# A change to a kernel

A Trainium2 kernel in raw Bass. Each change is traced through the code before it is run; then its result is given, and at the end why.

## The inputs

From the reference program:

~~~python
D_MODEL = 1024
BATCH = 1
SEQ = 2048
DEPTH = 1
CTX_LEN = 256
GRID_W = 64
EXPAND = 2
MIX_WIDTH = EXPAND * D_MODEL
HGRN_WIDTH = MIX_WIDTH // 2
FOURIER_WIDTH = MIX_WIDTH - HGRN_WIDTH
HGRN_HEAD_DIM = 128
HGRN_HEADS = HGRN_WIDTH // HGRN_HEAD_DIM
FOURIER_GROUPS = 4
FOURIER_GROUP_DIM = FOURIER_WIDTH // FOURIER_GROUPS
IN_WIDTH = 5 * HGRN_WIDTH + 2 * FOURIER_WIDTH
CHUNK = 32
POS_BASE = 10000.0
EPS = 1e-6
F_MIN = 1e-6
kernel_name = "hybrid_hgrn2_fnet_prefix"
F32 = jnp.float32
_drawn_inputs = setup_inputs
def setup_inputs(seed: int = 0) -> dict:
    key = jax.random.key(seed)
    ks = jax.random.split(key, 14)
    d = D_MODEL
    nrm = lambda k, s: jax.random.normal(k, s, dtype=F32)
    return {
        "x": nrm(ks[0], (BATCH, SEQ, d)),
        "c": nrm(ks[1], (BATCH, d)),
        "ctx": nrm(ks[2], (BATCH, CTX_LEN, d)),
        "c_ctx": nrm(ks[3], (d,)),
        "norm_w": 1.0 + 0.02 * nrm(ks[4], (DEPTH, d)),
        "w_ada": 0.5 * d ** -0.5 * nrm(ks[5], (DEPTH, d, 3 * d)),
        "b_ada": 0.01 * nrm(ks[6], (DEPTH, 3 * d)),
        "w_in": d ** -0.5 * nrm(ks[7], (DEPTH, d, IN_WIDTH)),
        "lower_bounds": 1.0 + 0.1 * nrm(ks[8], (2, DEPTH, HGRN_WIDTH)),
        "hgrn_norm_w": 1.0 + 0.02 * nrm(ks[9], (DEPTH, HGRN_WIDTH)),
        "w_fourier": FOURIER_GROUP_DIM ** -0.5 * nrm(ks[10], (DEPTH, FOURIER_GROUPS, FOURIER_GROUP_DIM, FOURIER_GROUP_DIM)),
        "b_fourier": 0.01 * nrm(ks[11], (DEPTH, FOURIER_WIDTH)),
        "w_out": MIX_WIDTH ** -0.5 * nrm(ks[12], (DEPTH, MIX_WIDTH, d)),
        "final_norm_w": 1.0 + 0.02 * nrm(ks[13], (d,)),
    }
def setup_inputs(seed=0):
    import zlib
    import numpy as np
    out = dict(_drawn_inputs(seed))
    spreads = {}
    factors = {'ctx': 51.148,
     'c_ctx': 64.0,
     'norm_w': 8.0,
     'b_ada': 8.0,
     'hgrn_norm_w': 27.864,
     'b_fourier': 51.017,
     'final_norm_w': 7.815}
    for name, (base, spread) in spreads.items():
        noise = np.random.default_rng([zlib.crc32(name.encode()), seed]).standard_normal(out[name].shape)
        drawn = base * np.exp(spread * noise) if base else spread * noise
        out[name] = __import__('jax').numpy.asarray(drawn.astype(out[name].dtype))
    for name, factor in factors.items():
        out[name] = (out[name] * factor).astype(out[name].dtype)
    return out
~~~

## The kernel

This version passes the check below. Parts that the changes do not touch are left out, as marked.

~~~python
from contextlib import ExitStack
from dataclasses import dataclass
import concourse.bass as bass
import numpy as np
from concourse import mybir
from concourse.alu_op_type import AluOpType as ALU
F32 = mybir.dt.float32
F32R = mybir.dt.float32r
U8 = mybir.dt.uint8
ACT = mybir.ActivationFunctionType
AX = mybir.AxisListType
P = 128
# ... lines 13 to 20 left out
FC = 256
# ... lines 22 to 30 left out
DMA = 16
# ... lines 32 to 35 left out
def wait_count(engine, sem, n):
    if n > 0:
        engine.wait_ge(sem, n)
# ... lines 39 to 65 left out
PIECES = {
# ... lines 67 to 70 left out
    "wave": (COL_U, ACT.Copy, 1.0),
# ... lines 72 to 77 left out
KB = 1024
WORK = 78 * KB
HALF_LINE = 64
# ... lines 81 to 100 left out
def front(nc, block, r, work, bank, x_rows, ctx_rows, w_ada, w_in, conds, b_ada, b_ada_cols, norm_w_cols, bounds_cols, row_codes, col_code, masks_in,
# ... lines 102 to 183 left out
    FUNC = (ACT.Copy, ACT.Silu)
# ... lines 185 to 398 left out
    def _(act):
# ... lines 400 to 408 left out
        def copy_row(i):
            act.wait_ge(row_done, i + 1)
            nc.scalar.activation(rows_sc[i][:], ps_row[i], ACT.Copy).then_inc(rows_copied, 1)
# ... lines 412 to 434 left out
        def evacuate_context_value(n):
            n_fill = fill_of(0, n, KT)
            act.wait_ge(product, n_fill + 1)
            nc.scalar.activation(v_ctx[:, :, n * W:(n + 1) * W], bank[n_fill % 4][:].rearrange("p (u w) -> p u w", u=2),
                                 ACT.Copy).then_inc(evacuated, 1)
# ... lines 440 to 453 left out
        def copy_key_t(h):
# ... lines 455 to 457 left out
            nc.scalar.activation(key_t[:], ps_kt, ACT.Copy).then_inc(key_t_copied, 1)
        def leave_state(h):
# ... lines 460 to 462 left out
            nc.scalar.activation(state[:], ps_s, ACT.Copy).then_inc(s_copied, 1)
# ... lines 464 to 719 left out
def heads(nc, block, r, front_room, work, bank, handed, w_in, one_minus_lb, ident, masks, h_hi, h_lo, states, value_rows, scratch, o_rows):
# ... lines 721 to 732 left out
    HC, VALUES, QUERY_W, RAW, GATE_W, OUT_ROWS, LITTLE = (work + i * KB for i in (60, 44, 28, 0, 8, 24, 76))
# ... lines 734 to 777 left out
        both = ap.rearrange(f"{lead} (n two b) -> {lead} n two b", two=2, b=size)
# ... lines 779 to 789 left out
        both = ap.rearrange(f"{lead} (n two b) -> {lead} n two b", two=2, b=MID)
# ... lines 791 to 976 left out
    def _(act):
        def split_high(h, j):
# ... lines 979 to 981 left out
            nc.scalar.activation(hi[PIECE_SLOT[j]][:], raw[:], ACT.Copy).then_inc(hi_done, 1)
# ... lines 983 to 1002 left out
        def step(h, g, last):
# ... lines 1004 to 1006 left out
            for d in range(2):
                wait_count(act, product[d], PROD * n + KEYS_T)
                nc.scalar.activation(key_t[d][:], ps[d][0][:], ACT.Copy).then_inc(key_t_copied[d], 1)
# ... lines 1010 to 1012 left out
            for d in range(2):
# ... lines 1014 to 1018 left out
                nc.scalar.activation(o[d][:], ps[d][2][:], ACT.Copy).then_inc(o_copied[d], 1)
# ... lines 1020 to 1182 left out
def tail(nc, block, r, heads_room, base, bank, left, ident, tables_in, chan_in, sign_cols_in, sign_row_in, w_fourier, b_cols_in, wave, gate_f, y_f,
         x_rows, row_codes, col_code, w_out, o_rows, gate_rows_a, gate_row, hgrn_cols_in, final_norm_w, out_rows):
    CC = FC // P
    H = D // 2
    F_FIRST = 6
    FOLD, SMALL_W, TAB = 0, 64 * KB + HALF_LINE, 80 * KB + 2 * HALF_LINE
    PARTS, ROWS, LITTLE = 144 * KB + 2 * HALF_LINE, 176 * KB + 3 * HALF_LINE, 204 * KB + 3 * HALF_LINE
# ... lines 1190 to 1203 left out
    cw_hi, cw_lo = (at(n, [P, 2, CC, FC], SMALL_W + HALF_LINE + (8 + 4 * i) * KB, F32R) for i, n in enumerate(("cw_hi", "cw_lo")))
# ... lines 1205 to 1210 left out
    mid_hi, mid_lo = (at(n, [1, FC], LITTLE + i * KB, F32R) for i, n in enumerate(("mid_hi", "mid_lo")))
# ... lines 1212 to 1233 left out
    ps_p, ps_w = ([bank[i + j][:].rearrange("p (t n) -> p t n", t=2) for j in range(2)] for i in (4, 6))
# ... lines 1235 to 1239 left out
    u_here, chan_here, small_here = sems("u_here", "chan_here", "small_here")
# ... lines 1241 to 1246 left out
    cw_done, cw_copied, cw_hi_done, cw_lo_done, mid_done, mid_hi_done, mid_lo_done = sems(
        "cw_done", "cw_copied", "cw_hi_done", "cw_lo_done", "mid_done", "mid_hi_done", "mid_lo_done")
    p_done, p_hi_done, p_lo_done = sems("p_done", "p_hi_done", "p_lo_done")
    y_done, sine_copied, combined, top_done, top_copied, y_gated = sems("y_done", "sine_copied", "combined", "top_done", "top_copied", "y_gated")
# ... lines 1251 to 1263 left out
    small = ((raw_sign, sign_cols_in), (raw_sign_row, sign_row_in[:, 0:2]), (b_cols, b_cols_in))
# ... lines 1265 to 1284 left out
    def _(pool):
# ... lines 1286 to 1293 left out
        pool.wait_ge(mid_done, FG)
# ... lines 1295 to 1307 left out
    def _(sp):
# ... lines 1309 to 1350 left out
        for dst, src in small:
            sp.dma_start(dst[:], src).then_inc(small_here, DMA)
# ... lines 1353 to 1372 left out
        sp.wait_ge(top_done, 2 * FG)
# ... lines 1374 to 1404 left out
    def _(v):
# ... lines 1406 to 1411 left out
        def fold_again(n, a):
            src, op = once[a // 2], (ALU.add, ALU.subtract, ALU.subtract, ALU.add)[a]
            if a == 0:
                half, out = halves[:, :, 0:QUART + 1], array(u, a)
                nc.vector.tensor_tensor(half[:, :, 0:QUART], src[:, :, 0:QUART], src[:, :, HALF:QUART:-1], op)
                nc.vector.tensor_copy(half[:, :, QUART:QUART + 1], src[:, :, QUART:QUART + 1]).then_inc(half_done, 1)
                v.wait_ge(half_done, 2 * n + 1)
                nc.vector.tensor_tensor(out[:, :, 0:EIGHTH], half[:, :, 0:EIGHTH], half[:, :, QUART:EIGHTH:-1], ALU.add)
                nc.vector.tensor_tensor(out[:, :, EIGHTH:QUART], half[:, :, 0:EIGHTH], half[:, :, QUART:EIGHTH:-1], ALU.subtract)
                nc.vector.tensor_copy(mid_in[:], half[:, :, EIGHTH:EIGHTH + 1]).then_inc(fold_done, 1)
                return
            if a == 2:
                half, out = halves[:, :, HALF:HALF + QUART + 1], array(u, a)
                nc.vector.tensor_tensor(half, src[:, :, 0:QUART + 1], src[:, :, HALF:QUART - 1:-1], op).then_inc(half_done, 1)
                v.wait_ge(half_done, 2 * n + 2)
                nc.vector.tensor_tensor(out[:, :, 0:EIGHTH], half[:, :, 0:EIGHTH], half[:, :, QUART:EIGHTH:-1], ALU.subtract)
                nc.vector.tensor_copy(out[:, :, EIGHTH:EIGHTH + 1], half[:, :, EIGHTH:EIGHTH + 1])
                nc.vector.tensor_tensor(out[:, :, EIGHTH + 1:QUART], half[:, :, 1:EIGHTH], half[:, :, QUART - 1:EIGHTH:-1],
                                        ALU.add).then_inc(fold_done, 1)
                return
            nc.vector.tensor_tensor(array(u, a), src[:, :, 0:QUART], src[:, :, HALF:QUART:-1], op).then_inc(fold_done, 1)
            if a == 3:
                v.wait_ge(fold_done, 5 * n + 4)
                nc.vector.tensor_copy(u[:, :, 3 * QUART:3 * QUART + 1], once[1][:, :, QUART:QUART + 1]).then_inc(fold_done, 1)
        def split_fold_low(n, a):
            v.wait_ge(fold_hi_done, 4 * n + a + 1)
            nc.vector.tensor_tensor(array(fold_lo, a), array(u, a), array(fold_hi, a).bitcast(F32), ALU.subtract).then_inc(fold_lo_done, 1)
# ... lines 1439 to 1442 left out
        def split_cw_low(n, i):
            v.wait_ge(cw_hi_done, 2 * n + i + 1)
            nc.vector.tensor_tensor(cw_lo[:, i], ps_w[i], cw_hi[:, i].bitcast(F32), ALU.subtract).then_inc(cw_lo_done, 1)
        def split_middle_low(n):
            v.wait_ge(mid_hi_done, n + 1)
            wait_count(v, top_done, 2 * n)
            nc.vector.tensor_tensor(mid_lo[0:1, :], ps_w[0][0:1, 0, :], mid_hi[0:1, :].bitcast(F32), ALU.subtract).then_inc(mid_lo_done, 1)
# ... lines 1450 to 1454 left out
        def combine(n, c, odd):
            m = 2 * n + c
            v.wait_ge(sine_copied, 2 * m + odd + 1)
            v.wait_ge(y_done, y_turn(m, odd))
            wait_count(v, y_gated, m)
            cos, sin = ps_y[odd], sine[:, odd, :]
            if odd:
                nc.vector.tensor_tensor(y[:, 1:HALF:2], cos[:], sin, ALU.subtract)
                nc.vector.tensor_tensor(y[:, SEQ - 1:HALF:-2], cos[:], sin, ALU.add).then_inc(combined, 1)
            else:
                below = y[:, 0:HALF].rearrange("p (m two s) -> p two m s", two=2, s=2)[:, :, :, 0]
                nc.vector.tensor_tensor(below, cos[:].rearrange("p (two m) -> p two m", two=2),
                                        sin.rearrange("p (two m) -> p two m", two=2), ALU.subtract)
                nc.vector.tensor_tensor(y[:, SEQ - 2:HALF:-4], cos[:, EIGHTH:], sin[:, EIGHTH:], ALU.add)
                nc.vector.tensor_tensor(y[:, SEQ - 4:HALF:-4], cos[:, 1:EIGHTH], sin[:, 1:EIGHTH], ALU.add).then_inc(combined, 1)
        def gate_y(n, c):
            m = 2 * n + c
            v.wait_ge(combined, 2 * m + 2)
            v.wait_ge(top_copied, m + 1)
            v.wait_ge(g_here[c], (n + 1) * DMA)
            nc.vector.scalar_tensor_tensor(g[c][:], y[:], b_cols[:, m:m + 1], g[c][:], ALU.add, ALU.mult).then_inc(y_gated, 1)
        def split_w_low(j):
            k = W_ORDER[j]
            v.wait_ge(w_hi_done, j + 1)
            if k >= KT:
                nc.vector.tensor_tensor(w_lo[k][:], w_raw[k][:], w_hi[k][:].bitcast(F32), ALU.subtract).then_inc(w_lo_done, 1)
            else:
                nc.vector.scalar_tensor_tensor(w_lo[k][:], w_raw[k][:], hn[:, k:k + 1], w_hi[k][:].bitcast(F32),
                                               ALU.mult, ALU.subtract).then_inc(w_lo_done, 1)
        def split_f_low(n):
            t, first, end = F_SPLITS[n]
            s = f_set(t)
            v.wait_ge(f_hi_done, n + 1)
            nc.vector.tensor_tensor(f_lo[s][:, first:end, :], f_raw[s][:, first:end, :], f_hi[s][:, first:end, :].bitcast(F32),
                                    ALU.subtract).then_inc(f_lo_done, 1)
        def add_directions(t):
            b = t % 2
            v.wait_ge(o_here[b], (t // 2 + 1) * 3 * DMA)
            nc.vector.tensor_tensor(o[0][b][:], o[0][b][:], o[1][b][:], ALU.add).then_inc(summed, 1)
        def reduce_squares(t):
            v.wait_ge(squared, t + 1)
            wait_count(v, inverted, t)
            nc.vector.tensor_reduce(stat[:, 0, :], by_head(work[:]), AX.X, ALU.add).then_inc(reduced, 1)
        def scale_heads(t):
            oo = o[0][t % 2]
            v.wait_ge(rooted, t + 1)
            nc.vector.reciprocal(stat[:, 2, :], stat[:, 1, :]).then_inc(inverted, 1)
            v.wait_ge(inverted, t + 1)
            inv = stat[:, 2, :].rearrange("p (h o) -> p h o", o=1).to_broadcast([P, HEADS, P])
            nc.vector.tensor_tensor(by_head(oo[:]), by_head(oo[:]), inv, ALU.mult).then_inc(scaled, 1)
            v.wait_ge(scaled, t + 1)
            nc.vector.tensor_tensor(oo[:], oo[:], ga[t % 2][:], ALU.mult).then_inc(gated, 1)
        def split_heads_low(t):
            v.wait_ge(a_hi_done, 2 * t + 2)
            for i in range(2):
                ks = slice(i * KT // 2, (i + 1) * KT // 2)
                last = nc.vector.tensor_tensor(a_lo[:, ks, :], ps_t[i], a_hi[:, ks, :].bitcast(F32), ALU.subtract)
            last.then_inc(a_lo_done, 1)
        def add_codes(t):
            b = t % 2
            v.wait_ge(x_here[b], (t // 2 + 1) * 2 * DMA)
            nc.vector.tensor_tensor(x[b][:, 0:H], x[b][:, 0:H], row[:], ALU.add)
            nc.vector.tensor_tensor(x[b][:, H:D], x[b][:, H:D], col[:], ALU.add).then_inc(coded, 1)
        def add_residual(t):
            b = t % 2
            v.wait_ge(a_used, t + 1)
            wait_count(v, row_squared, t)
            for j in range(2):
                cols = slice(j * H, (j + 1) * H)
                last = nc.vector.tensor_tensor(tmp[:, cols], ps_o[t % 3][j][:], res_gate[:, cols], ALU.mult)
            last.then_inc(products_used, 1)
            v.wait_ge(coded, t + 1)
            v.wait_ge(products_used, t + 1)
            nc.vector.tensor_tensor(x[b][:], x[b][:], tmp[:], ALU.add).then_inc(residual, 1)
        def finish(t):
            b = t % 2
            v.wait_ge(row_rooted, t + 1)
            nc.vector.reciprocal(fin[:, 2:3], fin[:, 1:2]).then_inc(row_inverted, 1)
            v.wait_ge(row_inverted, t + 1)
            nc.vector.scalar_tensor_tensor(x[b][:], x[b][:], fin[:, 2:3], fnw[:], ALU.mult, ALU.mult).then_inc(finished, 1)
        v.wait_ge(left.proj_done, left.all_units)
        nc.vector.memset(once[1][:, :, 0:1], 0.0)
        nc.vector.memset(once[1][:, :, HALF:HALF + 1], 0.0).then_inc(set_once, 1)
# ... lines 1538 to 1584 stand in the diff
                split_f_low(1)
            combine(n, 1, 1)
            gate_y(n, 1)
        v.wait_ge(hn_here, DMA)
        split_w_low(8)
        split_w_low(9)
        add_directions(0)
        split_f_low(2)
        split_w_low(10)
        reduce_squares(0)
        split_w_low(11)
        scale_heads(0)
        for n in range(3, 6):
            split_f_low(n)
        for j in range(12, 16):
            split_w_low(j)
        split_heads_low(0)
        add_directions(1)
        reduce_squares(1)
        scale_heads(1)
        split_f_low(6)
        add_directions(2)
        reduce_squares(2)
        scale_heads(2)
        v.wait_ge(rows_here, 4 * DMA)
        for t in range(NT):
            if t + 1 < NT:
                if t and t + 3 < NT:
                    split_f_low(t + 6)
                split_heads_low(t + 1)
            add_codes(t)
            add_residual(t)
            if t and t + 2 < NT:
                add_directions(t + 2)
            finish(t)
            if t and t + 2 < NT:
                reduce_squares(t + 2)
                scale_heads(t + 2)
    @block.scalar
    def _(act):
        def split_fold_high(n, a):
            act.wait_ge(fold_done, 5 * n + (a + 1 if a < 3 else 5))
            wait_count(act, p_done, 8 * n)
            nc.scalar.activation(array(fold_hi, a), array(u, a), ACT.Copy).then_inc(fold_hi_done, 1)
        def split_table_high(i):
            a = A_ORDER[i]
            act.wait_ge(table_here[a], DMA)
            nc.scalar.activation(tab_hi[a][:], tab_raw[a][:], ACT.Copy).then_inc(table_hi_done, 1)
# ... lines 1633 to 1641 stand in the diff
            nc.scalar.activation(p_hi[a][:, t:t + 2, :], ps_p[f % 2], ACT.Copy).then_inc(p_hi_done, 1)
        def copy_sine(n, c, odd):
            m = 2 * n + c
            act.wait_ge(y_done, y_turn(m, 2 + odd))
            wait_count(act, combined, 2 * m)
            nc.scalar.activation(sine[:, odd, :], ps_y[2 + odd][:], ACT.Copy).then_inc(sine_copied, 1)
        def copy_top(n, c):
            m = 2 * n + c
            act.wait_ge(top_done, m + 1)
            wait_count(act, y_gated, m)
            nc.scalar.activation(y[:, HALF:HALF + 1], ps_top[:, 0:1], ACT.Copy).then_inc(top_copied, 1)
        def split_w_high(j):
            k = W_ORDER[j]
            act.wait_ge(w_here[k], DMA)
            if k >= KT:
                nc.scalar.activation(w_hi[k][:], w_raw[k][:], ACT.Copy).then_inc(w_hi_done, 1)
            else:
                nc.scalar.activation(w_hi[k][:], w_raw[k][:], ACT.Copy, scale=hn[:, k:k + 1]).then_inc(w_hi_done, 1)
        def split_f_high(n):
            t, first, end = F_SPLITS[n]
            s = f_set(t)
            act.wait_ge(f_here[s], f_landed(n))
            nc.scalar.activation(f_hi[s][:, first:end, :], f_raw[s][:, first:end, :], ACT.Copy).then_inc(f_hi_done, 1)
        def square(t):
            act.wait_ge(summed, t + 1)
            wait_count(act, reduced, t)
            nc.scalar.activation(work[:], o[0][t % 2][:], ACT.Square).then_inc(squared, 1)
        def root(t):
            act.wait_ge(reduced, t + 1)
            nc.scalar.activation(stat[:, 1, :], stat[:, 0, :], ACT.Sqrt, scale=1.0 / P, bias=eps[:, 0:1]).then_inc(rooted, 1)
        def split_heads_high(t):
            act.wait_ge(turned, t + 1)
            wait_count(act, a_used, t)
            for i in range(2):
                nc.scalar.activation(a_hi[:, i * KT // 2:(i + 1) * KT // 2, :], ps_t[i], ACT.Copy).then_inc(a_hi_done, 1)
        def square_row(t):
            act.wait_ge(residual, t + 1)
            nc.scalar.activation(tmp[:], x[t % 2][:], ACT.Square, accum_out=fin[:, 0:1]).then_inc(row_squared, 1)
            act.wait_ge(row_squared, t + 1)
            nc.scalar.activation(fin[:, 1:2], fin[:, 0:1], ACT.Sqrt, scale=1.0 / D, bias=eps[:, 0:1]).then_inc(row_rooted, 1)
        def store(t):
            act.wait_ge(finished, t + 1)
# ... lines 1684 to 1691 stand in the diff
        split_fold_high(0, 3)
        act.wait_ge(small_here, len(small) * DMA)
        nc.scalar.activation(sign_cols[:], raw_sign[:], ACT.Copy).then_inc(signs_ready, 1)
        nc.scalar.activation(sign_row[:], raw_sign_row[:], ACT.Copy).then_inc(signs_ready, 1)
        for d in range(2):
# ... lines 1697 to 1719 stand in the diff
                for a in range(4):
                    split_fold_high(n + 1, a)
# ... lines 1722 to 1729 stand in the diff
                split_f_high(1)
            copy_sine(n, 1, 1)
            copy_top(n, 1)
        act.wait_ge(eps_set, 1)
        act.wait_ge(hn_here, DMA)
        split_w_high(8)
        split_w_high(9)
        split_f_high(2)
        split_w_high(10)
        act.wait_ge(stored[0], FG * DMA)
        square(0)
        split_w_high(11)
        root(0)
        for n in range(3, 6):
            split_f_high(n)
        for j in range(12, 16):
            split_w_high(j)
        split_heads_high(0)
        square(1)
        root(1)
        split_f_high(6)
        square(2)
        root(2)
        for t in range(NT):
            if t + 1 < NT:
                if t and t + 3 < NT:
                    split_f_high(t + 6)
                split_heads_high(t + 1)
            square_row(t)
            if t and t + 2 < NT:
                square(t + 2)
            store(t)
            if t and t + 2 < NT:
                root(t + 2)
        for b in range(2):
            act.wait_ge(out_stored[b], NT // 2 * DMA)
    @block.tensor
    def _(pe):
        def channel_weights(n):
            pe.wait_ge(w_four_here, (n + 1) * DMA)
            if n:
                pe.wait_ge(mid_lo_done, n)
                pe.wait_ge(cw_lo_done, 2 * n)
            for i in range(2):
                for m in range(CC):
                    for half in (slice(0, P), slice(P, FC)):
                        for k in range(CC):
                            done = nc.tensor.matmul(ps_w[i][:, m, half], chan[:, i, k, m * P:(m + 1) * P], w[:, k, half],
                                                    start=k == 0, stop=k == CC - 1)
# ... lines 1779 to 1785 stand in the diff
                                        start=k == 0, stop=k == CC - 1)
            done.then_inc(mid_done, 1)
        def channels(n):
            if n:
# ... lines 1790 to 1795 stand in the diff
                for t in range(2):
                    for k in range(CC):
                        at = slice(a * QUART + (f % 2 * 2 + t) * P, a * QUART + (f % 2 * 2 + t + 1) * P)
                        done = mm3(nc, ps_p[f % 2][:, t, :], fold_hi[:, k, at], fold_lo[:, k, at],
                                   cw_hi[:, a // 2, k, :], cw_lo[:, a // 2, k, :], k == 0, k == CC - 1)
                done.then_inc(p_done, 1)
        def waves(n, c):
            m = 2 * n + c
            ch = slice(c * P, (c + 1) * P)
            pe.wait_ge(mid_lo_done, n + 1)
            signs = sign_row[0:1, :].rearrange("p (o n) -> p o n", o=1).to_broadcast([1, EIGHTH // 2, 2])
            ones = sign_row[0:1, 0:1].to_broadcast([1, 2])
            for a in A_ORDER:
                pe.wait_ge(p_lo_done, 8 * n + 2 * a + 2)
                if n == 0 and c == 0:
                    pe.wait_ge(table_lo_done, A_ORDER.index(a) + 1)
                if m:
                    pe.wait_ge(combined, 2 * m - 1 if a in (0, 2) else 2 * m)
                if a % 2:
                    for t in range(QT):
                        done = mm3(nc, ps_y[a][:], p_hi[a][:, t, ch], p_lo[a][:, t, ch], tab_hi[a][:, t, :], tab_lo[a][:, t, :],
                                   t == 0, t == QT - 1)
                else:
                    for i, out in enumerate((slice(0, EIGHTH), slice(EIGHTH, QUART))):
                        for t in range(QT // 2):
                            at = i * QT // 2 + t
                            done = mm3(nc, ps_y[a][:, out], p_hi[a][:, at, ch], p_lo[a][:, at, ch], tab_hi[a][:, t, out], tab_lo[a][:, t, out],
                                       t == 0, t == QT // 2 - 1 and (a, i) != (0, 0))
                        if a == i == 0:
                            nc.tensor.matmul(ps_y[0][:, out], mid_hi[0:1, ch], signs, start=False, stop=False)
                            done = nc.tensor.matmul(ps_y[0][:, out], mid_lo[0:1, ch], signs, start=False, stop=True)
                done.then_inc(y_done, 1)
            pe.wait_ge(p_lo_done, 8 * n + 8)
            if c:
                pe.wait_ge(top_copied, m)
            for t in range(QT // 2):
                nc.tensor.matmul(ps_top[:, 0:2], p_hi[0][:, t, ch], sign_cols[:, t, :], start=t == 0, stop=False)
                nc.tensor.matmul(ps_top[:, 0:2], p_lo[0][:, t, ch], sign_cols[:, t, :], start=False, stop=False)
            nc.tensor.matmul(ps_top[:, 0:2], mid_hi[0:1, ch], ones, start=False, stop=False)
            nc.tensor.matmul(ps_top[:, 0:2], mid_lo[0:1, ch], ones, start=False, stop=True).then_inc(top_done, 1)
        def f_part(t, first, end):
            s = f_set(t)
            pe.wait_ge(f_lo_done, f_split(t, first))
            if first == 0 and t >= 3:
                pe.wait_ge(products_used, t - 2)
            for k in range(first, end):
                if t == 0:
                    pe.wait_ge(w_lo_done, k + 1)
                for j in range(2):
                    cols = slice(j * H, (j + 1) * H)
                    last = mm3(nc, ps_o[t % 3][j][:], f_hi[s][:, k, :], f_lo[s][:, k, :], w_hi[KT + k][:, cols], w_lo[KT + k][:, cols],
                               k == 0, False)
            if end == KT:
                last.then_inc(f_used, 1)
        def a_part(t, half):
            pe.wait_ge(a_lo_done, t + 1)
            for i in range(half * KT // 2, (half + 1) * KT // 2):
                k = W_ORDER[KT + i]
                if t == 0:
                    pe.wait_ge(w_lo_done, KT + i + 1)
                for j in range(2):
                    cols = slice(j * H, (j + 1) * H)
                    last = mm3(nc, ps_o[t % 3][j][:], a_hi[:, k, :], a_lo[:, k, :], w_hi[k][:, cols], w_lo[k][:, cols],
                               False, i == KT - 1)
            if half:
                last.then_inc(a_used, 1)
        def turn_heads(t):
            pe.wait_ge(gated, t + 1)
            if t:
                pe.wait_ge(a_lo_done, t)
            for k in range(KT):
                last = nc.tensor.transpose(ps_t[k // 4][:, k % 4, :], o[0][t % 2][:, k * P:(k + 1) * P], ident[:])
            last.then_inc(turned, 1)
        for d in range(2):
            pe.wait_ge(left.key_t_copied[d], left.steps)
# ... lines 1871 to 1877 stand in the diff
            if n == 0:
                for d in range(2):
                    pe.wait_ge(left.o_copied[d], left.steps)
                pe.wait_ge(small_here, len(small) * DMA)
                pe.wait_ge(signs_ready, 2)
            waves(n, 0)
            if n < FG - 1:
                channel_weights(n + 1)
            waves(n, 1)
        f_part(0, 0, F_FIRST)
        pe.wait_ge(top_copied, 2 * FG)
        f_part(1, 0, F_FIRST)
        pe.wait_ge(combined, 4 * FG)
        f_part(2, 0, F_FIRST)
        turn_heads(0)
        f_part(0, F_FIRST, KT)
        f_part(1, F_FIRST, KT)
        for t in range(NT):
            a_part(t, 0)
            if t + 1 < NT:
                turn_heads(t + 1)
            a_part(t, 1)
            if t == 0:
                f_part(2, F_FIRST, KT)
            elif t + 2 < NT:
                f_part(t + 2, 0, KT)
    return LATE
def program(nc, x, ctx, w_ada, b_ada, w_in, w_fourier, w_out, final_norm_w, conds, b_ada_cols, norm_w_cols, bounds_cols,
            hgrn_cols, b_fourier_cols, row_codes, col_code, masks_in, tables, chan_tables, sign_cols, sign_row, out):
    def scratch(name, shape):
        return nc.dram_tensor(name, shape, F32).ap()
    gate_row = scratch("residual_gate", (1, D))
    states = [scratch(f"context_state{d}", (HG, P)) for d in range(2)]
    value_rows, gate_rows_a = scratch("value_rows", (SEQ, HG)), scratch("gate_rows_a", (SEQ, HG))
    o_rows = [scratch(f"head_out{d}", (SEQ, HG)) for d in range(2)]
    pieces = {name: scratch(f"piece_{name}", (HG, SEQ)) for name in PIECES}
    y_f = scratch("fourier_out", (FW, SEQ))
    with Room(nc, "all") as r, Room(nc, "head") as heads_room:
        ident = r.sb("ident", [P, P])
        r.sb("lead", [P, HALF_LINE], U8)
        base = r.slab("room", TAIL_ROOM)
        bank = [r.ps(f"bank{i}") for i in range(8)]
        work = base + 128 * KB + 3 * HALF_LINE
        with Room(nc, "hidden") as s:
            masks = s.at("masks", [P, 2, MASKED, P], work + WORK, U8)
            one_minus_lb = s.at("one_minus_lb", [P, 2, HEADS], work + WORK + 2 * MASKED * P)
            h_hi = [s.at(f"h_hi{g}", [P, KT, GRP], base + g * H_GROUP, F32R) for g in range(NG)]
            h_lo = [s.at(f"h_lo{g}", [P, KT, GRP], base + (NG + g) * H_GROUP, F32R) for g in range(NG)]
        with nc.Block() as block:
            with Room(nc, "front") as front_room:
                handed = front(nc, block, front_room, work, bank, x[0], ctx[0], w_ada, w_in, conds, b_ada, b_ada_cols, norm_w_cols,
                               bounds_cols, row_codes, col_code, masks_in, ident, masks, one_minus_lb, base, h_hi, h_lo, states,
                               value_rows, gate_rows_a, pieces, gate_row)
                left = heads(nc, block, heads_room, front_room, work, bank, handed, w_in, one_minus_lb, ident, masks, h_hi, h_lo,
                             states, value_rows, pieces, o_rows)
            with Room(nc, "tail") as tail_room:
                late = tail(nc, block, tail_room, heads_room, base, bank, left, ident, tables, chan_tables, sign_cols, sign_row,
                            w_fourier[0].rearrange("g c d -> (g c) d"), b_fourier_cols, pieces["wave"], pieces["gate_f"], y_f, x[0],
                            row_codes, col_code, w_out, o_rows, gate_rows_a, gate_row, hgrn_cols, final_norm_w, out[0])
        with nc.Block() as block:
            @block.gpsimd
            def _(pool):
                for sem in late:
                    pool.sem_clear(sem)
def as_columns(v):
    return np.ascontiguousarray(np.asarray(v).reshape(-1, P).T)
def position_codes():
    quarter = D // 4
    omega = np.power(np.float32(10000.0), -np.arange(quarter, dtype=np.float32) / np.float32(quarter))
    def code(n):
        angle = (np.arange(n, dtype=np.float32)[:, None] * omega[None, :]).astype(np.float64)
        return np.concatenate([np.sin(angle), np.cos(angle)], axis=-1).astype(np.float32)
    return code(SEQ // GRID_W), code(GRID_W)
AS_GIVEN = ["x", "ctx", "w_ada", "b_ada", "w_in", "w_fourier", "w_out", "final_norm_w"]
def kernel(**inputs):
    import concourse.bacc as bacc
    from concourse.bass_utils import run_bass_kernel_spmd
    nc = bacc.Bacc("TRN2", target_bir_lowering=False, num_devices=1)
    row_code, col_code = position_codes()
    tables, chan_tables, sign_cols, sign_row = wave_tables()
# ... lines 1958 to 1976 left out
~~~

## The check

Each version is built for the chip and then run in the instruction-level simulator with its race detector on. The run must end, and the outputs must be finite and agree with the reference within bounds. A version can fail by a data race, a semaphore race, a deadlock, NaN or inf, wrong values, a read of memory that it has not written, or a refusal by the build. The simulator fills memory that was never written with NaN and refuses most reads of bytes that still belong to an earlier tile.

## Change 1, to the kernel above

~~~diff
--- before.py
+++ after.py
@@ -1538,47 +1538,50 @@
         v.wait_ge(set_once, 1)
         fold_once(0)
         fold_again(0, 0)
+        split_cw_low(0, 0)
+        split_fold_low(0, 0)
         fold_again(0, 1)
-        split_fold_low(0, 0)
-        split_cw_low(0, 0)
+        split_fold_low(0, 1)
+        split_cw_low(0, 1)
         fold_again(0, 2)
-        split_cw_low(0, 1)
-        split_fold_low(0, 1)
+        split_fold_low(0, 2)
         fold_again(0, 3)
-        split_fold_low(0, 2)
         split_fold_low(0, 3)
         for n in range(FG):
             last = n == FG - 1
-            split_middle_low(n)
-            if last:
-                split_w_low(0)
-                split_w_low(1)
             for f in range(8):
                 split_p_low(n, f)
+                if f == 4:
+                    split_middle_low(n)
                 if n == 0 and f % 2:
                     split_table_low(f // 2)
             if not last:
                 fold_once(n + 1)
-                for a in range(4):
-                    fold_again(n + 1, a)
+            else:
+                split_w_low(0)
+                split_w_low(1)
+            v.wait_ge(small_here, len(small) * DMA)
+            combine(n, 0, 0)
+            if not last:
+                fold_again(n + 1, 0)
+                fold_again(n + 1, 1)
             else:
                 split_w_low(2)
                 split_w_low(3)
-            v.wait_ge(small_here, len(small) * DMA)
-            combine(n, 0, 0)
-            if last:
-                split_w_low(4)
-                split_w_low(5)
             combine(n, 0, 1)
+            if not last:
+                fold_again(n + 1, 2)
+                fold_again(n + 1, 3)
             gate_y(n, 0)
             if not last:
-                for a in range(4):
+                split_fold_low(n + 1, 0)
+                split_cw_low(n + 1, 0)
+                for a in range(1, 4):
                     split_fold_low(n + 1, a)
-                for i in range(2):
-                    split_cw_low(n + 1, i)
+                split_cw_low(n + 1, 1)
             else:
-                split_w_low(6)
-                split_w_low(7)
+                for j in range(4, 8):
+                    split_w_low(j)
             combine(n, 1, 0)
             if last:
                 split_f_low(0)
@@ -1633,9 +1636,13 @@
         def split_cw_high(n, i):
             act.wait_ge(cw_done, 2 * n + i + 1)
             wait_count(act, p_done, 8 * n)
+            nc.scalar.activation(cw_hi[:, i], ps_w[i], ACT.Copy).then_inc(cw_hi_done, 1)
             if i == 0:
                 nc.scalar.activation(cw[:], ps_w[0], ACT.Copy).then_inc(cw_copied, 1)
-            nc.scalar.activation(cw_hi[:, i], ps_w[i], ACT.Copy).then_inc(cw_hi_done, 1)
+        def split_middle_high(n):
+            act.wait_ge(mid_done, n + 1)
+            wait_count(act, top_done, 2 * n)
+            nc.scalar.activation(mid_hi[0:1, :], ps_w[0][0:1, 0, :], ACT.Copy).then_inc(mid_hi_done, 1)
         def split_p_high(n, f):
             a, t = f // 2, f % 2 * 2
             act.wait_ge(p_done, 8 * n + f + 1)
@@ -1684,8 +1691,8 @@
             act.dma_start(out_rows[t * P:(t + 1) * P, :], x[t % 2][:]).then_inc(out_stored[t % 2], DMA)
         act.dma_start(hn[:], hgrn_cols_in).then_inc(hn_here, DMA)
         act.wait_ge(left.proj_done, left.all_units)
+        split_cw_high(0, 0)
         split_fold_high(0, 0)
-        split_cw_high(0, 0)
         split_fold_high(0, 1)
         split_cw_high(0, 1)
         split_fold_high(0, 2)
@@ -1697,23 +1704,19 @@
             act.wait_ge(left.o_stored[d], left.steps * DMA)
         for n in range(FG):
             last = n == FG - 1
-            act.wait_ge(mid_done, n + 1)
-            wait_count(act, top_done, 2 * n)
-            nc.scalar.activation(mid_hi[0:1, :], ps_w[0][0:1, 0, :], ACT.Copy).then_inc(mid_hi_done, 1)
+            for f in range(8):
+                split_p_high(n, f)
+                if f == 4:
+                    split_middle_high(n)
+                if n == 0 and f % 2:
+                    split_table_high(f // 2)
             if last:
                 split_w_high(0)
                 split_w_high(1)
-            for f in range(8):
-                split_p_high(n, f)
-                if n == 0 and f % 2:
-                    split_table_high(f // 2)
+            copy_sine(n, 0, 0)
             if last:
                 split_w_high(2)
                 split_w_high(3)
-            copy_sine(n, 0, 0)
-            if last:
-                split_w_high(4)
-                split_w_high(5)
             copy_sine(n, 0, 1)
             copy_top(n, 0)
             if not last:
@@ -1722,8 +1725,8 @@
                 for i in range(2):
                     split_cw_high(n + 1, i)
             else:
-                split_w_high(6)
-                split_w_high(7)
+                for j in range(4, 8):
+                    split_w_high(j)
             copy_sine(n, 1, 0)
             if last:
                 split_f_high(0)
@@ -1779,7 +1782,6 @@
                 done.then_inc(cw_done, 1)
         def middle(n):
             pe.wait_ge(cw_copied, n + 1)
-            pe.wait_ge(cw_lo_done, 2 * n + 2)
             pe.wait_ge(fold_done, 5 * n + 1)
             for k in range(CC):
                 done = nc.tensor.matmul(ps_w[0][0:1, 0, :], mid_in[:, k, :], cw[:, k, :],
@@ -1790,6 +1792,10 @@
                 pe.wait_ge(top_copied, 2 * n)
             for f in range(8):
                 a = f // 2
+                if f % 4 == 0:
+                    pe.wait_ge(cw_lo_done, 2 * n + f // 4 + 1)
+                if f == 4:
+                    middle(n)
                 if f % 2 == 0:
                     pe.wait_ge(fold_lo_done, 4 * n + a + 1)
                 wait_count(pe, p_lo_done, 8 * n + max(f - 1, 0))
@@ -1871,7 +1877,6 @@
         pe.wait_ge(chan_here, DMA)
         channel_weights(0)
         for n in range(FG):
-            middle(n)
             if n == 0:
                 pe.wait_ge(left.proj_copied, left.all_units)
             channels(n)
~~~

### Trace

1. The hunks in order.
 - DVE prologue: interleaves `fold_again`, `split_cw_low`, `split_fold_low` for n=0 (`u`, `fold_lo`, `cw_lo`, `ps_w` = banks 6 and 7).
 - DVE loop: `split_middle_low(n)` moves after `split_p_low(n, 4)`. `fold_again(n+1, ·)` goes between the combines, the weight splits move later, and `split_cw_low(n+1, 0)` moves before folds 1..3.
 - ACT `split_cw_high`: `cw_hi[:, i]` is now written before `cw`. A new `split_middle_high` holds the former inline code.
 - ACT prologue: `split_cw_high(0, 0)` comes first.
 - ACT loop: the middle split follows `split_p_high(n, 4)`, and weight splits 0..5 move later.
 - PE: `middle` loses `cw_lo_done >= 2n+2` and is called inside `channels` at f=4. New waits on `cw_lo_done` stand at f=0 and f=4.

2. Do the early channel matmuls read `cw_hi` and `cw_lo` too soon? They index `a // 2` with a=f//2, so f=0..3 reads set 0 and f=4..7 reads set 1. The waits are `2 * n + f // 4 + 1`, which gives 2n+1 at f=0 and 2n+2 at f=4. For n=0 these are 1 and 2, and for n=3 they are 7 and 8. `cw_lo_done` follows `cw_hi_done` through `split_cw_low`, so both halves of each set are ready.

3. Does `middle` overwrite bank 6 before its readers finish? The readers are `cw_hi` and `cw` on ACT and `cw_lo` on DVE. The wait removed from `middle` now stands directly above the call: at f=4 `cw_lo_done >= 2n+2`. `cw_copied >= n+1` remains inside it and covers the copy. The PE write is therefore ordered after all three reads.

4. Does the later `middle` meet the next group's writers? `cw` for n+1 is written after `wait_count(act, p_done, 8 * n)` with n+1, that is 8(n+1). PE matmuls complete in program order, as the Trainium skill's TensorE page states, so `middle(n)` ended before p_done 8n+5. `mid_in` is rewritten by `fold_again(n+1, 0)` on DVE, after `split_middle_low(n)`, whose `mid_hi_done >= n+1` came from `mid_done`. `channel_weights(n+1)` waits `mid_lo_done >= n+1` before writing bank 6.

5. Can the p loop lock up? PE at f=4 waits p_lo_done 8n+3, supplied by DVE trips 0..2. It then runs `middle` and gives p_done 8n+5. ACT splits f=4 and then waits mid_done n+1, already given. DVE splits f=4, then waits mid_hi_done n+1. PE at f=7 needs p_lo_done 8n+6, which is DVE trip f=5, after the middle split. The top_done 2n waits are met because `waves(n-1, 1)` precedes `channels(n)` on PE. No cycle appears here. `mid_hi` and `mid_lo` reach `waves` through mid_lo_done n+1.

6. Prologue, n=0. ACT runs cw 0, fold 0, fold 1, cw 1, fold 2, fold 3. DVE runs fold_again 0, cw low 0, fold low 0, fold_again 1, fold low 1, cw low 1, fold_again 2, fold low 2, fold_again 3, fold low 3. ACT needs fold_done 1, 2, 3 and 5, each incremented before DVE waits on the matching fold_hi_done 1, 2, 3, 4. The cw_done values come from `channel_weights(0)`, which needs neither engine's prologue. This order runs through.

7. Loop, n=0 to n=1. DVE does combine(0,0,0), folds 0 and 1, combine(0,0,1), folds 2 and 3, then gate_y. ACT supplies copy_sine twice and copy_top before asking for fold_done 6, 7, 8, 10. The second copy_sine waits combined 0, so it needs nothing from the folds. PE's `channel_weights(1)` sits between the waves and needs mid_lo_done 1 and cw_lo_done 2. Whether `halves` shares bytes with `y` or `sine` is decided in omitted allocation lines, so nothing is concluded there.

8. Last trip, n=FG-1. Weight splits 0,1, then 2,3, then 4..7 come in the same j order on ACT and DVE, so `w_hi_done >= j+1` still names the right split. All move later or stay. `pool.wait_ge(mid_done, FG)` is met in `channels`, before p_done 8n+5, and ACT reaches `split_w_high(0)` only after the whole p loop. What Pool then loads is not printed.

9. The swap in `split_cw_high`. Previously the `cw` copy of `ps_w[0]` was issued first and `cw_hi` second, and ACT's strict FIFO put the increment of `cw_hi_done` after both reads of bank 6. Now `cw_hi[:, 0]` increments `cw_hi_done` first, then `nc.scalar.activation(cw[:], ps_w[0], ACT.Copy)` reads bank 6 again. DVE's `split_cw_low(n, 0)` waits only `cw_hi_done >= 2n+1` and reads `ps_w[0]` of the same bank, on all 128 partitions. Does any line order those two reads? `cw_copied` is waited on only by PE in `middle`. None does.

10. Do they overlap in time? For group 1, ACT runs fold highs 0..3 and then `split_cw_high(1, 0)`. DVE needs only fold high 0 for `split_fold_low(1, 0)` and can then be parked at `cw_hi_done >= 3`. That increment releases DVE just as ACT begins the 512-column copy. The Trainium skill's PSUM page counts ScalarE reading with VectorE reading on one bank and quadrant as a `PSUM_COLLISION`, and says colliding readers get wrong data. Neither read changes the stored bytes, so a detector that looks only for write conflicts would be silent. The rule on that page covers this pair.

11. Operands in the swapped pair are as before: ACT reads fp32 PSUM and writes SBUF, and `cw_lo` has one PSUM input. `cw` is written before `middle` reads it, closed by `cw_copied`.

12. Forecast: waits, counts and turn order hold. The one fault met is the unordered ACT and DVE read of bank 6, opened by the swap, first possible at n=0 and likely at n=1. A bank conflict report is expected. The main doubt is whether two reads are reported, since no bytes are written by either.

Verdict before the run: it fails with a data race (chance of passing: 45 in 100).

### Result

The version failed with a data race.

~~~text
PsumBankConflict: PSUM bank conflict (core 0): DVE READ(all_bank6) and the earlier Activation READ(all_bank6) both use PSUM bank 6, partitions 0-31, and nothing orders them: the earlier instruction is Activation instruction #811 and engine DVE is only synchronized with Activation instructions through #810.
Prior Instruction I-24263 : ACT Activation out=[dt.float32@tail_cw_22961_set:[[512, 128], [1, 512]]] in=[dt.float32@all_bank6_set:[[512, 128], [1, 512]], 0, 1, 0] func=ActivationFunctionType.Copy  update:S[tail_cw_copied]++1
Current Instruction I-23418 : DVE TensorTensor wait:S[tail_cw_hi_done]>=1 out=[dt.float32r@tail_cw_lo_22963_set:[[1024, 128], [1, 512]]] in=[dt.float32@all_bank6_set:[[512, 128], [1, 512]], dt.float32@tail_cw_hi_22962_set:[[1024, 128], [1, 512]]] op=AluOpType.subtract  update:S[tail_cw_lo_done]++1
~~~

## Trying a fix

Steps 9 and 10 found it: Activation #811 is the `tail_cw` copy reading bank 6, while `tail_cw_hi_done>=1` orders DVE only through #810, the `cw_hi` write. DVE's wait must cover both ACT reads, so the swapped line goes back last; nothing consumes `cw_hi` earlier.

~~~diff
--- before.py
+++ after.py
@@ -1637,7 +1637,7 @@
             act.wait_ge(cw_done, 2 * n + i + 1)
             wait_count(act, p_done, 8 * n)
-            nc.scalar.activation(cw_hi[:, i], ps_w[i], ACT.Copy).then_inc(cw_hi_done, 1)
             if i == 0:
                 nc.scalar.activation(cw[:], ps_w[0], ACT.Copy).then_inc(cw_copied, 1)
+            nc.scalar.activation(cw_hi[:, i], ps_w[i], ACT.Copy).then_inc(cw_hi_done, 1)
         def split_middle_high(n):
             act.wait_ge(mid_done, n + 1)
~~~

With `cw` issued before `cw_hi`, the count on `cw_hi_done` follows both ACT reads of bank 6, so `split_cw_low(n, 0)` starts after them. No count or space changes, and no wait is added. The stop came at n=0, so the later `middle`, the folds between the combines and the delayed weight splits have not yet run. Their printed waits hold, but left-out allocations and loads could still hide a second fault. Chance of passing: 85 in 100.

The patched version passed the check.

The run confirms that the restored order clears the conflict and that nothing later in the change then fails the check; the patched version was not run on a chip. It cures the fault and gives up only the early issue of `cw_hi`. "nothing consumes `cw_hi` earlier" needs a limit: `split_cw_low` on DVE did start on that count, while PE waits for `cw_lo_done`. No other printed place needs the same mend.

## Why change 1 failed

The deciding rule is on the Trainium skill's PSUM page: two engines on one bank and quadrant at once collide, reads against reads included. Before the change, ACT's strict FIFO and the increment on the later `cw_hi` instruction made the one DVE wait cover both ACT reads of bank 6.

If the reads overlap on a chip, the page measures `PSUM_COLLISION`, mostly with wrong data for the colliding readers.

The trace in hindsight. Steps 9 and 10 decided it: the first names the pair, the bank and the missing wait, the second the PSUM rule. Step 5 has one order wrong: at f=4 PE calls `middle` before its wait on p_lo_done 8n+3, not after it; the p loop still runs through. The check reported the pair at n=0, which step 12 allowed as first possible; its message is about a missing order, so it does not weigh the overlap in time that step 10 describes for group 1. The result settles step 12's doubt: the detector reports two unordered reads of one bank. Step 7 left the placement of `halves`, `y` and `sine` open, and step 8 left Pool's loads open, both on omitted lines; the patched version passes with the moved folds and splits, so the check finds no fault there.

To carry over. When two accesses of one PSUM bank and quadrant on one engine swap places, check that what another engine waits on before touching the same bank and quadrant still covers both, as a count raised by the last of them does; on one bank and quadrant, two reads by different engines need an order too.
